# A change to a kernel

A Trainium2 kernel in Tile. Each change is traced through the code before it is run; then its result is given, and at the end why.

## The inputs

From the reference program:

~~~python
D_MODEL = 1024
BATCH = 1
SEQ = 256
DEPTH = 2
HEAD_DIM = 64
DIL_GROUPS = ((128, 1), (512, 4), (2048, 16))
HEADS_PER_DIL_GROUP = 4
N_HEADS_A = HEADS_PER_DIL_GROUP * len(DIL_GROUPS)
N_HEADS_B = 6
N_HEADS_C = 6
N_HEADS = N_HEADS_A + N_HEADS_B + N_HEADS_C
MIX_WIDTH = N_HEADS * HEAD_DIM
WIDTH_A = HEADS_PER_DIL_GROUP * HEAD_DIM
WIDTH_B = N_HEADS_B * HEAD_DIM
WIDTH_C = N_HEADS_C * HEAD_DIM
ROPE_DIM = HEAD_DIM // 4
ROPE_THETA = 500000.0
MOBA_BLOCK = 256
MOBA_TOPK = 3
MOBA_QCHUNK = 32
SB_QBLOCK = 128
D_FF = 4 * D_MODEL
N_BRANCHES = 3
NORM_EPS = 1e-6
IN_COLS = 3 * MIX_WIDTH + N_BRANCHES * D_MODEL
GRID_W = 64
CTX_LEN = 256
MIX_WIDTH_2 = D_MODEL
GROUP_WIDTH = MIX_WIDTH_2 // 2
N_Q_HEADS = GROUP_WIDTH // HEAD_DIM
N_KV_HEADS = N_Q_HEADS // 4
KV_WIDTH = N_KV_HEADS * HEAD_DIM
HYENA_WIDTH = GROUP_WIDTH
HYENA_ORDER = 2
HYENA_SHORT_CONV = 3
HYENA_EMB = 33
HYENA_HIDDEN = 64
HYENA_DECAY_TARGET = 1e-2
HYENA_SHORT_DECAY_PCT = 0.3
Q_BLOCK = 128
def setup_inputs(seed=0):
    out = dict(first_inputs(seed))
    for name, value in second_inputs(seed + 1).items():
        if name != "x":
            out[name + "_2"] = value
    return out
def setup_inputs(seed=0):
    import zlib
    import numpy as np
    out = dict(_drawn_inputs(seed))
    spreads = {}
    factors = {'glob_q_norm_2': 8.0,
     'glob_k_norm_2': 8.0,
     'hy_conv_b_2': 2.932,
     'win_q_norm_2': 8.0,
     'win_k_norm_2': 8.0,
     'win_sink_2': 8.0,
     'nat_q_norm_2': 8.0,
     'nat_k_norm_2': 8.0,
     'nat_rpb_2': 36.111}
    for name, (base, spread) in spreads.items():
        noise = np.random.default_rng([zlib.crc32(name.encode()), seed]).standard_normal(out[name].shape)
        drawn = base * np.exp(spread * noise) if base else spread * noise
        out[name] = jnp.asarray(drawn.astype(out[name].dtype))
    for name, factor in factors.items():
        out[name] = (out[name] * factor).astype(out[name].dtype)
    return out
~~~

## The kernel

This version passes the check below. Parts that the changes do not touch are left out, as marked.

~~~python
import functools
import math
from contextlib import ExitStack
import numpy as np
import concourse.bass as bass
import concourse.tile as tile
from concourse import mybir
F32 = mybir.dt.float32
F32R = mybir.dt.float32r
AF = mybir.ActivationFunctionType
ALU = mybir.AluOpType
PSUM = bass.MemoryType.PSUM
P = 128
T = 256
D = 1024
NCH = D // P
EPS = 1e-6
NEG = -1e30
def _rope1():
    inv = np.exp(np.float32(-math.log(500000.0)) * np.arange(0, 16, 2, dtype=np.float32) / np.float32(16)).astype(np.float32)
    ang = np.arange(T, dtype=np.float32)[:, None] * inv[None, :]
    cos, sin = np.cos(ang).T.astype(np.float32), np.sin(ang).T.astype(np.float32)
    c, s = np.ones((P, T), np.float32), np.zeros((P, T), np.float32)
    for h in (0, 64):
        c[h:h + 8], c[h + 8:h + 16] = cos, cos
        s[h:h + 8], s[h + 8:h + 16] = -sin, sin
    return c, s
# ... lines 28 to 32 left out
    add = lambda m: np.where(m, 0.0, NEG).astype(np.float32)
# ... lines 34 to 39 left out
    kk = np.arange(P)
    tri = -(kk[:, None] >= kk[None, :]).astype(np.float32)
    parts = {
        "ident": np.eye(P, dtype=np.float32),
        "mean": np.full((P, P), 1.0 / D, np.float32),
        "tri": tri,
        "neg1": np.full((P, P), -1.0, np.float32),
        "ropec": rc, "ropes": rs,
# ... lines 48 to 52 left out
MAGIC = 12582912.0
SIN = [(-1.0) ** i / math.factorial(2 * i + 1) for i in range(10)]
TWO_PI = (6.28125, 0.0019353071795864769)
HYPOS = 33
SHUF8 = [i ^ 8 if i < 16 else i for i in range(32)]
QK_A = [("q", 0), ("q", 1), ("q", 2), ("q", 3), ("q", 4), ("q", 5), ("k", 0), ("k", 1), ("k", 2), ("k", 3), ("k", 4), ("k", 5)]
QK_B = [("q", 6), ("q", 7), ("k", 6), ("k", 7), ("q", 8), ("k", 8)]
QK_C = [("q", 9), ("q", 10), ("k", 9), ("k", 10), ("q", 11), ("k", 11)]
QK_ORDER = QK_A + QK_B + QK_C
GATE_ORDER = [b * 8 + 2 * i + j for i in range(4) for b in range(3) for j in range(2)]
HYPOS = 33
PERM = np.concatenate([np.arange(64) + 64 * h for p in range(4) for h in (p, p + 4)])
def _consts2():
    t = np.arange(T)
    row, col = (t // 64).astype(np.float32), (t % 64).astype(np.float32)
# ... lines 68 to 111 left out
def _fm_tiles(w):
    k, f = w.shape
    return w.reshape(k // P, P, f // P, P).transpose(2, 1, 0, 3).reshape(f // P, P, k)
def _tm_tiles(w, n, m=2):
    f = w.shape[1]
    return w.reshape(NCH // m, m, P, f // n, n).transpose(3, 0, 2, 1, 4).reshape(f // n, NCH // m, P, m * n)
# ... lines 118 to 140 left out
    at = lambda names, sizes: dict(zip(names, np.cumsum((0,) + sizes)))
    off = at(("aq", "ak", "av", "hu", "ag", "hg"), (512, 128, 128, 1536, 512, 512))
# ... lines 143 to 145 left out
    off = at(("wq", "wk", "wv", "nq", "nk", "nv", "wg", "ng"), (512, 128, 128, 512, 512, 512, 512, 512))
# ... lines 147 to 169 left out
    row, cl = t // 64, t % 64
# ... lines 171 to 178 left out
class _K:
    NU = {"u": 36, "v": 16}
    def __init__(self, tc, ctx, ins):
        self.tc, self.nc, self.ins = tc, tc.nc, ins
        pool = lambda n, **kw: ctx.enter_context(tc.tile_pool(name=n, bufs=1, **kw))
        self.res, self.wp, self.up, self.tp = pool("res"), pool("w"), pool("u"), pool("t")
        self.ps = pool("ps", space=PSUM)
        self.log_table, self.tanhs = None, []
        self.pending, self.rate = [], 1
        self.flows, self.tail = [], None
    def psum(self, tag="mm"):
        return self.ps.tile([P, 512], F32, name="ps_" + tag, tag=tag, bufs={"mm": 3, "s": 2, "n": 1, "t": 1, "o": 1}[tag])
    def u(self, name, dtype=F32, tag="u"):
        return self.up.tile([P, 512], dtype, name=name, tag=tag, bufs=self.NU[tag])
    def pair(self, name, tag="u"):
        t = self.u(name, F32R, tag)
        return t[:, :T], t[:, T:]
    def parts(self, name):
        return self.u(name, F32R), self.u(name, F32R)
    def t2(self, name, dtype=F32, tag="q"):
        return self.tp.tile([P, 512], dtype, name=name, tag="t2" + tag, bufs={"a": 8, "q": 4, "h": 4}[tag])
    def t1(self, name, cols=T, tag="q"):
        if cols != T:
            return self.tp.tile([P, cols], F32, name=name, tag=f"t{cols}", bufs=24)
        return self.tp.tile([P, T], F32, name=name, tag="t1" + tag, bufs={"a": 2, "q": 4}[tag])
    def tmp(self, name, cols):
        return self.t1(name) if cols == T else self.t2(name)
    def load(self, src, name="c", tag="u"):
        t = self.u(name, tag=tag)
        t = t[:src.shape[0], :src.shape[1]]
        self.nc.sync.dma_start(t, src)
        return t
    def behind(self, ins, after):
        for i in after:
            self.tc.add_manual_dep(ins.ins, i.ins.name, mybir.DependencyInfo(mybir.DependencyClass.NoSync, mybir.DependencyReason.DATA),
                                   reason="order on an engine")
        return ins
    def table(self, after=(), name="natural_log_exp_and_others"):
        return self.behind(self.nc.scalar.preload_act_table_set(name), after)
    def split(self, hi, lo, v):
        self.nc.scalar.copy(hi, v)
        self.nc.vector.tensor_sub(lo, v, hi)
    def raw(self, src, n=1024, pieces=1):
        t = self.wp.tile([P, 1024], F32, name="raw", tag="raw", bufs=5)
        for i in range(pieces):
            s = slice(i * n // pieces, (i + 1) * n // pieces)
            self.nc.sync.dma_start(t[:, s], src[:, s])
        return t[:, :n]
    def weights(self, src, n=1024, pool=False, pieces=1):
        raw = self.raw(src, n, pieces)
        hi = self.wp.tile([P, 1024], F32R, name="hi", tag="hi", bufs=3)
        lo = self.wp.tile([P, 1024], F32R, name="lo", tag="lo", bufs=3)
        for i in range(pieces):
            s = slice(i * n // pieces, (i + 1) * n // pieces)
            self.nc.scalar.copy(hi[:, s], raw[:, s])
            (self.nc.gpsimd if pool else self.nc.vector).tensor_sub(lo[:, s], raw[:, s], hi[:, s])
        for _ in range(self.rate):
            if self.pending:
                self.pending.pop(0)()
        return hi, lo
    def pause(self, n=1):
        while n and self.flows:
            if next(self.flows[0], self) is self:
                self.flows.pop(0)
            else:
                n -= 1
    def drain(self, n=100):
        for flow in self.flows[:n]:
            for _ in flow:
                pass
        self.flows = self.flows[n:]
    def settle(self):
        if self.tail:
            fn, self.tail = self.tail, None
            fn()
    def stream(self, srcs, first=(), depth=1, pool=()):
        ahead = list(first)
        for i, src in enumerate(srcs):
            ahead.append(self.weights(src, pool=i in pool, pieces=2 if first and not i else 1))
            if len(ahead) > depth:
                yield ahead.pop(0)
        yield from ahead
    def mm3(self, out, w, x, start, stop):
        mm = self.nc.tensor.matmul
        (wh, wl), (xh, xl) = w, x
        mm(out, wh, xh, start=start, stop=False)
        mm(out, wh, xl, start=False, stop=False)
        mm(out, wl, xh, start=False, stop=stop)
    def fm(self, *args):
        _run(self.fmg(*args))
    def fmg(self, out, w, at, acts, start=True, stop=True):
        hi, lo = w
        n = len(acts)
        for c in range(n):
            s = slice((at + c) * P, (at + c + 1) * P)
            self.mm3(out, (hi[:, s], lo[:, s]), acts[c], start and c == 0, stop and c == n - 1)
            if c % 4 == 3:
                yield
    def tm(self, srcs, n, h, emit):
        acc = [self.psum() for _ in range(2)]
        for c2, src in enumerate(srcs):
            hi, lo = self.weights(src, 2 * n)
            for t, p in enumerate(acc):
                s = slice(t * P, (t + 1) * P)
                for c in (2 * c2, 2 * c2 + 1):
                    cs = slice((c % 2) * n, (c % 2 + 1) * n)
                    xh, xl = h[c]
                    self.mm3(p[:, :n], (xh[:, s], xl[:, s]), (hi[:, cs], lo[:, cs]), c == 0, c == NCH - 1)
                yield
        for t, p in enumerate(acc):
            emit(t, p[:, :n])
    def rsqrt(self, r, v, t):
        nc = self.nc
        self.last_ln = nc.scalar.activation(r, v, AF.Ln, bias=self.eps[:v.shape[0]])
        if self.log_table:
            self.behind(self.last_ln, [self.log_table])
        nc.scalar.activation(r, r, AF.Exp, scale=-0.5)
        nc.vector.scalar_tensor_tensor(t, v, EPS, r, op0=ALU.add, op1=ALU.mult)
        nc.vector.scalar_tensor_tensor(t, t, -0.5, r, op0=ALU.mult, op1=ALU.mult)
        nc.vector.scalar_tensor_tensor(r, t, 1.5, r, op0=ALU.add, op1=ALU.mult)
    def acc(self):
        return _Squares(self)
    def rstd(self, acc):
        p = self.psum("n")
        acc.mean(p[:, :T])
        r = self.tp.tile([P, T], F32, name="rstd", tag="rstd", bufs=3)
        self.rsqrt(r, p[:, :T], self.t1("nt"))
        return r
    def sigmoids(self, pairs):
        nc = self.nc
        with self.tc.issue_after(self.last_exp.ins):
            done = [nc.scalar.activation(out, x, AF.Sigmoid) for out, x in pairs]
        self.table(done)
    def exp(self, *args, **kw):
        self.last_exp = self.nc.scalar.activation(*args, **kw)
    def exp_rows(self, sb, mn, scale, src=None):
        ls = self.t1("ls", 1)
        self.exp(sb, sb if src is None else src, AF.Exp, scale=scale, bias=mn, accum_out=ls)
        return ls
class _Squares:
    def __init__(self, k):
        self.k, self.sum = k, k.tp.tile([P, T], F32, name="acc", tag="acc", bufs=2)
    def add(self, c, x, g=1.0):
        nc = self.k.nc
        if c == 0:
            nc.scalar.activation(self.sum, x, AF.Square, scale=g)
            return
        sq = self.k.tp.tile([P, T], F32, name="sq", tag="sq", bufs=2)
        nc.scalar.activation(sq, x, AF.Square, scale=g)
        if c == NCH - 1:
            self.last = sq
        else:
            nc.gpsimd.tensor_add(self.sum, self.sum, sq)
    def mean(self, p):
        for i, a in enumerate((self.sum, self.last)):
            self.k.nc.tensor.matmul(p, self.k.mean, a, start=i == 0, stop=i == 1)
    def mean_tok(self, p, t):
        for i, a in enumerate((self.sum, self.last)):
            self.k.nc.tensor.matmul(p, a[:, t * P:(t + 1) * P], self.k.mean[:, :2], start=i == 0, stop=i == 1)
def _run(pieces):
    for _ in pieces:
        pass
def _flow(parts):
    tail = None
    for part in parts:
        while True:
            try:
                next(part)
            except StopIteration as e:
                if tail:
                    tail()
                tail = e.value
                break
            if tail:
                tail()
                tail = None
            yield
    if tail:
        tail()
def _cut(parts, i):
    return tuple(t[:, i * T:(i + 1) * T] for t in parts)
def _bc(ap, n):
    return ap[:, None, :].to_broadcast([P, n, ap.shape[-1]])
def _v3(t):
    return t.rearrange("p (a b) -> p a b", b=T)
def _half(half):
    return slice(half * 64, half * 64 + 64)
WARM = 13
DEPTH = 2
POOL = (4, 7, 10)
PP = [((), ()), ((1,), ()), ((), (1,)), (1,), (), (), ()]
PA = [1, 1, 2, 1, 3, 1]
PB = [1, 2, 1, 2, 1]
def block1(k, x, first, layers=(0, 1), fill=None):
    nc, ins = k.nc, k.ins
    g1 = k.g1
    def gx(c, gi):
        g = g1[:, gi * 8 + c:gi * 8 + c + 1]
        hi, lo = k.pair("h")
        nc.scalar.activation(hi, x[c], AF.Copy, scale=g)
        nc.vector.scalar_tensor_tensor(lo, x[c], g, hi, op0=ALU.mult, op1=ALU.subtract)
        return hi, lo
    h = []
    for c in range(NCH):
        if c % 2 == 0 and k.start:
            k.start.pop(0)()
        h.append(gx(c, 2 * layers[0]))
    acc = None
    for l in layers:
        rstd = rtok = None
        qkt, vt, oT = {}, {}, []
        ct = [k.load(ins["c1"][:, 256 + 512 * i:768 + 512 * i], "c1") for i in range(5)]
        rope_ = ct[0]
        maska = (ct[1][:, :384], (ct[2], ct[3][:, :T]))
        maskb = (ct[1][:, 384:], (ct[3][:, T:],))
        maskc, tri = ct[4][:, :384], ct[4][:, 384:]
        def rstd_tok():
            p = k.psum("n")
            for t in range(2):
                acc.mean_tok(p[:, 2 * t:2 * t + 2], t)
            r = k.t1("rtok", 4)
            k.rsqrt(r, p[:, :4], k.t1("ntok", 4))
            return r
        late = []
        def qk_block(b, rope):
            nonlocal acc
            p = k.psum()
            for f in range(2):
                yield from k.fmg(p[:, f * T:(f + 1) * T], next(wqk), 0, h)
            if acc is None:
                acc = k.acc()
                for c in range(NCH):
                    acc.add(c, x[c])
            def post():
                out = k.u("qk")
                if rope:
                    t, sh = k.t2("qs"), k.t2("sh")
                    nc.vector.stream_shuffle(sh, p, SHUF8)
                    nc.vector.tensor_tensor(_v3(t), _v3(p), _bc(rope_[:, :T], 2), op=ALU.mult)
                    nc.vector.tensor_tensor(_v3(sh), _v3(sh), _bc(rope_[:, T:], 2), op=ALU.mult)
                    nc.vector.tensor_add(out, t, sh)
                else:
                    nc.vector.tensor_tensor(_v3(out), _v3(p), _bc(rstd, 2), op=ALU.mult)
                for f in range(2):
                    qkt[QK_ORDER[2 * b + f]] = out[:, f * T:(f + 1) * T]
            if b > 1:
                post()
                return
            late.append(post)
            def posts():
                nonlocal rstd, rtok
                rstd, rtok = k.rstd(acc), rstd_tok()
                nc.vector.tensor_tensor(_v3(rope_), _v3(rope_), _bc(rstd, 2), op=ALU.mult)
                late[0]()
                k.pending.insert(0, late[1])
            return posts if b else None
        def v_group(n):
            def emit(t, p):
                v = k.u("v")[:, :384]
                nc.scalar.activation(v, p, AF.Copy, scale=rtok[:, 2 * t:2 * t + 1])
                vt[n, t] = v
            yield from k.tm([ins["wv"][l, n, i] for i in range(4)], 384, h, emit)
        def pv(o, heads, pT, start, stop):
            for t in range(2):
                for half in range(2):
                    n, off = divmod(heads[half], 6)
                    out, p = (o[_half(half), P * t:T], pT[half][:, T * t:T * t + T - P * t])
                    nc.tensor.matmul(out, vt[n, t][:, off * 64:off * 64 + 64], p, start=start and t == 0, stop=stop and t == 1)
        def softmax_pair(hs, masks):
            ng = len(hs[0])
            prob = []
            for qt in range(2):
                nk = (qt + 1) * P
                sbs = [[k.t2("sb", tag="a")] + ([k.t1("sb", tag="a")] if ng * nk > 512 else []) for _ in range(2)]
                prev = [1e30, 1e30]
                per = 512 // nk
                for i, g in enumerate(range(0, ng, per)):
                    n = min(ng - g, per)
                    sp = [k.psum("s") for _ in range(2)]
                    for j in range(n):
                        for half in range(2):
                            hd, ps = hs[half][g + j], _half(half)
                            nc.tensor.matmul(sp[half][:, j * nk:(j + 1) * nk], qkt["q", hd // 2][ps, qt * P:(qt + 1) * P],
                                             qkt["k", hd // 2][ps, :nk], start=True, stop=True)
                    mask = masks[1][i] if qt else masks[0]
                    for half in range(2):
                        mn = k.t1("mn", 1)
                        nc.vector.tensor_tensor_reduce(out=sbs[half][i][:, :n * nk], in0=sp[half][:, :n * nk], in1=mask, scale=-0.125,
                                                       scalar=prev[half], op0=ALU.add, op1=ALU.min, accum_out=mn)
                        prev[half] = mn
                    if g + per < ng:
                        k.pause(PA[0])
                for half in range(2):
                    sb = [s[:, :min(512, ng * nk - 512 * i)] for i, s in enumerate(sbs[half])]
                    ls = [k.exp_rows(s, prev[half], -1.0) for s in sb]
                    if len(sb) > 1:
                        nc.vector.tensor_add(ls[0], ls[0], ls[1])
                    nc.vector.reciprocal(ls[0], ls[0])
                    for s in sb:
                        nc.vector.tensor_scalar(s, s, ls[0], None, op0=ALU.mult)
                    prob.append(sb)
                k.settle()
                k.pause(PA[1 + qt])
            o = k.psum("o")
            for g in range(ng):
                pT = []
                for half in range(2):
                    tp = k.psum("tn"[half])
                    p0, p1 = prob[half], prob[2 + half]
                    nc.tensor.transpose(tp[:, :P], p0[0][:, g * P:(g + 1) * P], k.ident)
                    nc.tensor.transpose(tp[:, P:T], p1[g // 2][:, g % 2 * T:g % 2 * T + P], k.ident)
                    nc.tensor.transpose(tp[:, T:T + P], p1[g // 2][:, g % 2 * T + P:(g % 2 + 1) * T], k.ident)
                    pT.append(k.t2("pT", tag="a"))
                    nc.scalar.copy(pT[half][:, :384], tp[:, :384])
                k.pause(PA[3])
                if g < ng - 1:
                    pv(o, [hs[half][g] for half in range(2)], pT, g == 0, False)
            def tail():
                pv(o, [hs[half][ng - 1] for half in range(2)], pT, ng == 1, True)
                output(o)
            k.tail = tail
        def stick_pair(hds):
            sps, aa, ze = [k.psum("s") for _ in range(2)], [], []
            for t in range(2):
                for half in range(2):
                    ps, hd = _half(half), hds[half]
                    q, kk = qkt["q", hd // 2][ps], qkt["k", hd // 2][ps]
                    nc.tensor.matmul(sps[half][:, t * T:(t + 1) * T - P * t], kk[:, t * P:(t + 1) * P], q[:, t * P:], start=True, stop=True)
            for half in range(2):
                z, e = (k.t2(n, tag="a")[:, :384] for n in ("z", "e"))
                nc.vector.scalar_tensor_tensor(z, sps[half][:, :384], 0.125, maskc, op0=ALU.mult, op1=ALU.add)
                nc.scalar.activation(e, z, AF.Abs)
                nc.scalar.activation(e, e, AF.Exp, scale=-1.0)
                nc.scalar.activation(e, e, AF.Ln, bias=1.0)
                nc.vector.scalar_tensor_tensor(e, z, 0.0, e, op0=ALU.max, op1=ALU.add)
                ze.append((z, e))
            k.settle()
            k.pause(PA[4])
            for half, (z, e) in enumerate(ze):
                a = k.t2("a", tag="a")[:, :384]
                lp = k.psum("tn"[half])
                nc.tensor.matmul(lp[:, :T], tri, e[:, :T], start=True, stop=False)
                nc.tensor.matmul(lp[:, P:T], k.neg1, e[:, T:T + P], start=False, stop=True)
                nc.tensor.matmul(lp[:, T:T + P], tri, e[:, T:T + P], start=True, stop=True)
                nc.vector.tensor_add(a, lp[:, :384], z)
                k.exp(a, a, AF.Exp)
                aa.append(a)
            k.pause(PA[5])
            def tail():
                o = k.psum("o")
                pv(o, hds, aa, True, True)
                output(o)
            k.tail = tail
        def output(o):
            hi, lo = k.pair("oT", "v")
            k.split(hi, lo, o[:, :T])
            oT.append((hi, lo))
        gates = {}
        def gate(b):
            p = k.psum()
            for f in range(2):
                yield from k.fmg(p[:, f * T:(f + 1) * T], k.weights(ins["wg"][l, 2 * b + f]), 0, h)
            gt = k.u("gt")
            nc.vector.tensor_tensor(_v3(gt), _v3(p), _bc(rstd, 2), op=ALU.mult)
            gates[b % 3, b // 3] = gt
        wqk = k.stream([ins["wqk"][l, i] for i in range(len(first), 12)], first, DEPTH, POOL)
        first = ()
        _run(_flow([qk_block(b, True) for b in range(6)] + [v_group(0), v_group(1)]))
        wqk = k.stream([ins["wqk"][l, i] for i in range(12, 18)])
        k.flows = [_flow([qk_block(b, True) for b in range(6, 9)] + [v_group(2)])]
        for p in range(2):
            softmax_pair([[g * 4 + 2 * p + half for g in range(3)] for half in range(2)], maska)
        k.drain()
        wqk = k.stream([ins["wqk"][l, i] for i in range(18, 24)])
        k.flows = [_flow([qk_block(b, False) for b in range(9, 12)] + [v_group(3)])]
        for p in range(6, 9):
            softmax_pair([[2 * p], [2 * p + 1]], maskb)
# ... lines 556 to 560 left out
        k.drain()
        k.sigmoids([(g, g) for _, g in sorted(gates.items(), key=lambda i: i[0][::-1])] + (fill(l, 0) if fill else []))
        mg = []
        def split_mg(m):
            for f in range(2):
                hi, lo = k.pair("mg")
                k.split(hi, lo, m[:, f * T:(f + 1) * T])
                mg.append((hi, lo))
        for b in range(4):
            ws = [k.weights(ins["wo"][l, 2 * b + f]) for f in range(2)]
            if b:
                split_mg(m)
            m = k.t2("m")
            for i, (c0, n) in enumerate(((0, 2), (2, 3), (5, 3))):
                p = k.psum(("mm", "s", "mm")[i])
                for f in range(2):
                    k.fm(p[:, f * T:(f + 1) * T], ws[f], c0, oT[c0:c0 + n])
                t = k.t2("mt") if i else m
                nc.vector.tensor_mul(t, p, gates[i, b])
                if i:
                    nc.gpsimd.tensor_add(m, m, t)
        h = []
        acc = k.acc()
        early = []
        for c in range(2):
            early.append((k.psum(), k.weights(ins["wo"][l, 8 + c])))
            k.fm(early[c][0][:, :T], early[c][1], 0, mg[:6], True, False)
        split_mg(m)
        for c in range(NCH):
            if c < 2:
                p, w = early[c]
                k.fm(p[:, :T], w, 6, mg[6:], False, True)
            else:
                p = k.psum()
# ... lines 595 to 599 left out
        for hf in range(2):
            u = []
            for b in range(8 * hf, 8 * hf + 8):
# ... lines 603 to 609 left out
                if fill:
                    fill(l, 1)
                r, uh, ul = k.t2("r"), k.u("uh", F32R, "v"), k.u("ul", F32R, "v")
                nc.scalar.activation(r, p, AF.Relu)
                nc.vector.tensor_mul(r, r, r)
                k.split(uh, ul, r)
                for f in range(2):
                    s = slice(f * T, (f + 1) * T)
                    u.append((uh[:, s], ul[:, s]))
            if hf:
                h = []
                if l == layers[-1]:
                    acc2 = k.acc()
            for c in range(NCH):
# ... lines 624 to 631 left out
                if hf:
                    if l != layers[-1]:
                        h.append(gx(c, 2 * l + 2))
                    acc.add(c, x[c])
                    if l == layers[-1]:
                        acc2.add(c, x[c], g1[:, 32 + c:33 + c])
    if fill:
# ... lines 639 to 641 left out
    if fill:
        gg = k.res.tile([P, NCH], F32, name="gg")
# ... lines 644 to 648 left out
        rr = k.tp.tile([P, T], F32, name="rstd", tag="rstd", bufs=3)
        k.rsqrt(rr, v, k.t1("nt"))
        nc.vector.tensor_mul(rr, rr, rf)
        hx = modulate(k, x, lambda c: gg[:, c:c + 1], lambda c: k.ada[:, 0, c, 0:1], rr, 2)
    def finish(after=()):
        for c in range(NCH):
            k.behind(nc.vector.scalar_tensor_tensor(x[c], x[c], g1[:, 32 + c:33 + c], rf, op0=ALU.mult, op1=ALU.mult), after)
    if fill:
        return hx, finish
    finish()
def ada(k):
    nc, ins, g2 = k.nc, k.ins, k.g2
    sc = k.res.tile([P, NCH, 2], F32, name="sc")
    e = k.res.tile([P, NCH, 2], F32, name="sce")
    b = k.res.tile([P, 2, 24], F32, name="bada")
    out = k.res.tile([P, 2, 24, 2], F32, name="adaT")
# ... lines 665 to 668 left out
    groups = [[(l, s) for s in range(4)] for l in range(2)] + [[(l, s) for l in range(2) for s in (4, 5)]]
    for i, group in enumerate(groups):
        ps = k.psum("o")
        for c in range(NCH):
            raws = [k.raw(ins["wada"][i, c, :, 1024 * n:1024 * n + 1024]) for n in range(2)]
            for g in range(4):
                nc.tensor.matmul(ps[32 * g:32 * g + 2, :], sc[:, c, :], raws[g // 2][:, 512 * (g % 2):512 * (g % 2) + 512],
                                 start=c == 0, stop=c == NCH - 1)
            if c < NCH - 1:
                yield
        rows = k.t2("rows")
        nc.gpsimd.memset(rows, 0.0)
        tp = k.psum("o")
        for g in range(4):
            r = slice(32 * g, 32 * g + 2)
            nc.scalar.copy(rows[r, :], ps[r, :])
        for j in range(4):
            nc.tensor.transpose(tp[:, j * P:(j + 1) * P], rows[:, j * P:(j + 1) * P], k.ident)
        tv = tp.rearrange("p (a b) -> p a b", b=P)
        for g, (l, s) in enumerate(group):
            nc.vector.tensor_tensor(out[:, l, 4 * s:4 * s + 4, :], tv[:, :, 32 * g:32 * g + 2],
                                    b[:, l, 4 * s:4 * s + 4, None].to_broadcast([P, 4, 2]), op=ALU.add)
# ... lines 691 to 696 left out
def hyena_spectra(k, spec):
# ... lines 698 to 728 left out
    ny = k.res.tile([P, 4], F32, name="ny")
    nyr = k.res.tile([P, 4], F32R, name="nyr")
# ... lines 731 to 787 left out
def context(k):
    nc, ins = k.nc, k.ins
    cx = []
    for c in range(0, NCH, 2):
        t = k.u("cx")
        nc.sync.dma_start(_v3(t), ins["ctx"][:, c:c + 2])
        cx += [t[:, :T], t[:, T:]]
    return cx
# ... lines 796 to 798 left out
    def chunk(c):
        hi, lo = h[c]
        t = k.t1("mt")
        nc.vector.scalar_tensor_tensor(t, xs[c], scale(c), r, op0=ALU.mult, op1=ALU.mult)
        nc.scalar.activation(hi, t, AF.Identity, bias=shift(c))
        nc.vector.scalar_tensor_tensor(lo, t, shift(c), hi, op0=ALU.add, op1=ALU.subtract)
# ... lines 805 to 812 left out
def modnorm(k, xs, l, j, rate=0):
    acc = k.acc()
    for c in range(NCH):
        acc.add(c, xs[c])
    adc = lambda which: lambda c: k.ada[:, l, 8 * which + c, j:j + 1]
    return modulate(k, xs, adc(1), adc(0), k.rstd(acc), rate)
def block2(k, x, spec):
# ... lines 820 to 823 left out
    g8 = k.res.tile([P, 22], F32, name="g8")
    nc.vector.tensor_scalar(g8, g2[:, :22], 0.125, None, op0=ALU.mult)
    nsink = k.res.tile([P, 8], F32, name="nsink")
# ... lines 827 to 829 left out
    def proj(src, b, hs, pool=()):
        ws = [k.weights(src[2 * b + f], pool=f in pool) for f in range(2)]
        out = []
        for h in hs:
            p = k.psum()
            for f in range(2):
                yield from k.fmg(p[:, f * T:(f + 1) * T], ws[f], 0, h)
            out.append(p)
        return out
# ... lines 839 to 856 left out
    def silu2(p, tanh):
        out = k.u("sg")
        k.tanhs.append(k.behind(nc.scalar.activation(out, p, AF.Tanh, scale=0.5), [tanh]))
        nc.vector.scalar_tensor_tensor(out, out, 1.0, p, op0=ALU.add, op1=ALU.mult)
        return [out[:, :T], out[:, T:]]
    def values(p, tag="u"):
        vf, out = k.t1("vf"), k.u("vt", tag=tag)
        nc.scalar.copy(vf, p)
        def later():
            tp = k.psum("n")
            for t in range(2):
                nc.tensor.transpose(tp[:, t * P:(t + 1) * P], vf[:, t * P:(t + 1) * P], k.ident)
            nc.scalar.copy(out[:, :T], tp[:, :T])
        return [out[:, :P], out[:, P:T]], later
    def attend(out, q, keys, vs, mask=None, sc=None):
        nk = sum(a[0].shape[-1] for a in keys)
        n0 = keys[0][0].shape[-1] if mask else 0
        nt = nk // P
        pT = [[k.t2("pT", tag="a") for _ in range(nt // 2)] for _ in range(2)]
# ... lines 876 to 911 left out
        for t in range(2):
            for half in range(2):
# ... lines 914 to 918 left out
                k.pause(PB[2])
        def tail():
            o = k.psum("o")
            for i in range(nt):
                for half in range(2):
                    nc.tensor.matmul(o[_half(half), :T], vs[half][i][:, :64], _v3(pT[half][i // 2])[:, i % 2, :], start=i == 0, stop=i == nt - 1)
            nc.scalar.copy(out, o[:, :T])
        k.tail = tail
    def attend_pairs(fn, out, start=0, stop=2):
        for i in range(start, stop):
            os_ = k.u("os", tag="v")
            for f in range(2):
                out.append(os_[:, f * T:(f + 1) * T])
                fn(out[-1], 2 * i + f)
    def gated(o, sg, out):
        y = k.t1("y")
        nc.vector.scalar_tensor_tensor(y, sg, 0.5, o, op0=ALU.mult, op1=ALU.mult)
        hi, lo = k.pair("y")
        k.split(hi, lo, y)
        out.append((hi, lo))
    def project_out(y, j, xx):
        for c in range(NCH):
            p = k.psum()
            k.fm(p[:, :T], k.weights(ins["wo2"][0, c]), 0, y)
            nc.vector.scalar_tensor_tensor(xx[c], p[:, :T], adc(0, 2, c, j), xx[c], op0=ALU.mult, op1=ALU.add)
    def tables():
        fw, gi = (k.u("fwh", F32R), k.u("fwl", F32R)), [(k.u("gih", F32R), k.u("gil", F32R)) for _ in range(2)]
        k.split(*fw, k.raw(ins["hfw"], 512))
        raw = k.raw(ins["hgi"])
        for i in range(2):
            k.split(*gi[i], raw[:, 512 * i:512 * i + 512])
        return fw, gi
    vs, qs, os_, kt, parts = [None, None], [[], []], [[], []], k.parts("kall"), {}
    def kv(s):
        p, = yield from proj(ins["w2e"], 6, hs[s:s + 1], PP[0][s])
        vs[s], values_ = values(p[:, T:])
        norm = qknorm(p[:, :T], T, "gk", s == 1, False, _cut(kt, s))
        def later():
            values_()
            norm()
        return later
    def query(s, b):
        p, = yield from proj(ins["w2e"], 7 + b, hs[s:s + 1], PP[1][s])
        q = k.parts("q")
        qs[s] += [_cut(q, 0), _cut(q, 1)]
        return qknorm(p, 512, "gq", s == 1, True, q)
# ... lines 965 to 977 left out
    class Conv:
        def __init__(self, s, o):
            self.s, self.o = s, o
        def front(self):
            self.sides = []
            for half, op in enumerate((ALU.add, ALU.subtract)):
                e = k.t2("he", tag="h")
                for i in range(2):
                    z = _v3(parts[self.s, self.o, i])
                    nc.vector.tensor_tensor(e[:, i * T:(i + 1) * T].rearrange("p (a b) -> p a b", a=2), z[:, :, :P], z[:, :, 255:127:-1], op=op)
                tp = k.psum("tn"[half])
                for c in range(4):
                    nc.tensor.transpose(tp[:, c * P:(c + 1) * P], e[:, c * P:(c + 1) * P], k.ident)
                eh, el = k.u("eh", F32R, "v"), k.u("el", F32R, "v")
                k.split(eh, el, tp)
                self.sides.append((eh, el))
        def middle(self):
            Ae, Ao, Be, Bo, Ny = sp[self.o]
            self.Y = []
            for cols, ms in ((((0, 0), (1, 2)), (Ae, Be, Ny)), (((1, 3), (0, 1)), (Ao, Bo, Ao))):
                zp = []
                for side, col in cols:
                    q = k.psum("s")
                    w = slice(P * col, P * col + P)
                    k.mm3(q, (fw[0][:, w], fw[1][:, w]), self.sides[side], True, True)
                    zp.append(q)
                for m0, m1, op in ((ms[0], ms[1], ALU.subtract), (ms[1], ms[2], ALU.add)):
                    t0, t1 = k.t2("h0", tag="h"), k.t2("h1", tag="h")
                    nc.vector.tensor_mul(t0, zp[0], m0)
                    nc.vector.tensor_mul(t1, zp[1], m1)
                    nc.vector.tensor_tensor(t0, t0, t1, op=op)
                    yh, yl = k.u("Yh", F32R, "v"), k.u("Yl", F32R, "v")
                    k.split(yh, yl, t0)
                    self.Y.append((yh, yl))
                k.pause(PB[3])
        def back(self):
            s, o = self.s, self.o
            for i in range(2):
                out = k.psum("o")
                for c in (2 * i, 2 * i + 1):
                    w = slice(c * P, c * P + P)
                    for n, (yh, yl) in enumerate(self.Y):
                        gh, gl = gi[n // 2]
                        g = slice(T * (n % 2), T * (n % 2) + T)
                        k.mm3(out[:, (c % 2) * T:(c % 2) * T + T], (yh[:, w], yl[:, w]), (gh[:, g], gl[:, g]), n == 0, n == 3)
                nc.vector.tensor_mul(parts[s, o + 1, i], out, parts[s, o + 1, i])
    hx, finish = (yield) or (None, None)
    hs = [k.hc, hx or modnorm(k, x, 0, 0)]
    _run(_flow([kv(0)] + [query(0, b) for b in range(2)]))
    k.flows = [_flow([kv(1)] + [query(1, b) for b in range(2)])]
    for s in range(2):
# ... lines 1029 to 1033 left out
        v = vs[0] + vs[1] if s else vs[0]
        vh = [[a[:, _half(half)] for a in v] for half in range(2)]
        attend_pairs(lambda o, pr: attend(o, qs[s][pr], keys, vh), os_[s])
    k.pause()
    k.settle()
# ... lines 1039 to 1041 left out
    def spectra(o):
        ts = [k.t2("spec", tag="a") for _ in range(5)]
        for i, t in enumerate(ts):
            nc.sync.dma_start(t, spec[o][:, i, :])
        sp.append(ts)
    def gates(b):
        for s, p in enumerate((yield from proj(ins["w2e"], 9 + b, hs, PP[3] if b == 0 else ()))):
            for f, g in enumerate(silu2(p, tanh)):
                gated(os_[s][2 * b + f] if b < 2 else parts[s, 2, b - 2][:, f * T:(f + 1) * T], g, ys[s])
    ys = [[], []]
    convs = [Conv(s, o) for o in range(2) for s in (1, 0)]
    k.flows = [_flow([hyena_in(b) for b in (4, 5)])]
    spectra(0)
    for i, conv in enumerate(convs):
        if i == 2:
            k.drain()
# ... lines 1058 to 1073 left out
    band = k.load(ins["band"], "band")
    kw, vw = k.parts("kw"), [None, None]
    q, sg, os_, kn, vn = {}, [], [], {}, {}
    def queries(b, g, eighth):
        p, = yield from proj(ins["w2o"], b, [hx], PP[4] if b < 5 else PP[5])
        t = k.parts("q")
        for f in range(2):
            q[2 * (b - 3) + f] = _cut(t, f)
        return qknorm(p, 512, g, eighth, True, t)
    def window():
        todo = []
        for s, p in enumerate((yield from proj(ins["w2o"], 0, hs, PP[4]))):
            vw[1 - s], values_ = values(p[:, T:], "v")
            todo += [values_, qknorm(p[:, :T], T, "wk", s == 1, False, _cut(kw, 1 - s))]
        return lambda: [f() for f in todo[::2] + todo[1::2]]
    def near_keys(b):
        todo = []
        for s, p in enumerate((yield from proj(ins["w2o"], 1 + b, hs, PP[6]))):
            kn[b, s] = k.parts("kn")
            todo.append(qknorm(p, 512, "nk", False, False, kn[b, s]))
        return lambda: [f() for f in todo]
    def near_values(b):
        ws = [k.weights(ins["w2v"][b, i]) for i in range(2)]
        for s in range(2):
            p = k.psum()
            for t in range(2):
                for c in range(NCH):
                    hi, lo = ws[c // 4]
                    cs = slice((c % 4) * T, (c % 4 + 1) * T)
                    xh, xl = hs[s][c]
                    ts = slice(t * P, (t + 1) * P)
                    k.mm3(p[:, t * T:(t + 1) * T], (xh[:, ts], xl[:, ts]), (hi[:, cs], lo[:, cs]), c == 0, c == NCH - 1)
                    if c % 4 == 3:
                        yield
            vn[b, s] = k.u("vn", tag="v")
            nc.scalar.copy(vn[b, s], p)
    def neighbours(o, pr):
        bias = [k.load(ins["rpb"][2 * pr + half], "rpb", "v") for half in range(2)]
        b = pr // 2
        at = [(2 * pr + half) % 4 * 64 for half in range(2)]
        attend(o, q[4 + pr], [_cut(kn[b, s], pr % 2) for s in (1, 0)],
               [[vn[b, s][:, t * T + a:t * T + a + 64] for s in (1, 0) for t in range(2)] for a in at], bias)
    def gate(b):
        p, = yield from proj(ins["w2o"], 7 + b, [hx])
        sg.extend(silu2(p, tanh))
    def project(at):
        y = []
        for c in range(at, at + 4):
            gated(os_[c], sg[c], y)
        for c in range(NCH):
            p = k.psum()
            yield from k.fmg(p[:, :T], k.weights(ins["wo2"][1, c, :, at * P:(at + 4) * P], 4 * P), 0, y)
            nc.vector.scalar_tensor_tensor(x[c], p[:, :T], adc(1, 2, c, 0), x[c], op0=ALU.mult, op1=ALU.add)
    _run(_flow([queries(3 + b, "wq", True) for b in range(2)] + [window(), near_keys(0)]))
    vh = [[v[:, _half(half)] for v in vw[0] + vw[1]] for half in range(2)]
    k.flows = [_flow([queries(5, "nq", False), near_values(0), near_keys(1), queries(6, "nq", False)])]
    attend_pairs(lambda o, pr: attend(o, q[pr], [_cut(kw, 0), _cut(kw, 1)], vh, [band, band], 2 * pr), os_)
    k.drain()
    tanh = k.table([k.last_ln], "exp_and_others")
    k.flows = [_flow([near_values(1)]), _flow([gate(b) for b in range(4)] + [project(0)])]
    attend_pairs(neighbours, os_, 0, 1)
    if len(k.flows) > 1:
        k.drain(1)
    attend_pairs(neighbours, os_, 1, 2)
    k.pause(2)
    k.settle()
    k.drain()
    _run(project(4))
def _program(tc, ins, out, stop=7):
    nc = tc.nc
    with ExitStack() as ctx:
        k = _K(tc, ctx, ins)
        k.table()
        k.neg1 = k.res.tile([P, P], F32, name="neg1")
        nc.gpsimd.memset(k.neg1, -1.0)
        p = k.psum("o")
        for _ in range(WARM):
            nc.tensor.matmul(p[:, :P], k.neg1, k.neg1, start=True, stop=True)
        k.g1 = k.res.tile([P, 40], F32, name="g1")
        nc.scalar.dma_start(k.g1, ins["g1"])
        x = [k.res.tile([P, T], F32, name=f"x{c}") for c in range(NCH)]
        raw = k.wp.tile([P, 1024], F32, name="raw", tag="raw", bufs=5)
        hi = k.wp.tile([P, 1024], F32R, name="hi", tag="hi", bufs=3)
        lo = k.wp.tile([P, 1024], F32R, name="lo", tag="lo", bufs=3)
        cut = [slice(0, 256), slice(256, 512), slice(512, 1024)]
        for c in range(NCH):
            (nc.scalar if c % 2 else nc.sync).dma_start(x[c], ins["x"][:, c])
            if c in (0, 1, 3):
                at = cut[(0, 1, None, 2)[c]]
                nc.sync.dma_start(raw[:, at], ins["wqk"][0, 0, :, at])
        first = [(hi, lo)]
        k.start = [functools.partial(k.split, hi[:, at], lo[:, at], raw[:, at]) for at in cut]
        im = k.res.tile([P, 2 * P], F32, name="im")
        k.pending.append(lambda: nc.sync.dma_start(im, ins["c1"][:, :2 * P]))
        k.ident, k.mean = im[:, :P], im[:, P:]
        k.eps = k.res.tile([P, 1], F32, name="eps")
        nc.gpsimd.memset(k.eps, EPS)
        bo = k.res.tile([P, 2 * P], F32, name="bo")
        k.g2 = k.res.tile([P, 78], F32, name="g2")
        k.blk, k.ones = bo[:, :P], bo[:, P:]
        dp = ctx.enter_context(tc.tile_pool(name="dp", bufs=1, space=bass.MemoryType.DRAM))
        spec = [dp.tile([P, 5, 512], F32, name=f"spec{o}") for o in range(2)]
        steps, more = ada(k), hyena_spectra(k, spec)
        calls = 0
        def rest():
            yield from steps
            k.hc = modnorm(k, context(k), 0, 1, 1)
        def fill(l, at):
            nonlocal calls
            if at == 0:
                if l == 0:
                    nc.sync.dma_start(bo, ins["blk"])
                    nc.sync.dma_start(k.g2, ins["g2"])
                return next(steps) if l == 0 else []
            if at == 1:
                calls += 1
                if l == 0 or calls % 2 == 0:
                    next(more, None)
                if calls % 2:
                    next(left if l else steps, None)
            if (l, at) == (1, 3):
                _run(left)
                _run(more)
# ... lines 1197 to 1201 left out
        if stop & 4:
            if not stop & 2:
                k.last_exp = nc.scalar.activation(k.neg1[:, :1], k.neg1[:, :1], AF.Copy)
                k.sigmoids(fill(0, 0))
                fill(1, 3)
# ... lines 1207 to 1213 left out
def kernel(**inputs):
    import concourse.bacc as bacc
    from concourse.bass_utils import run_bass_kernel_spmd
    arrays = _layout(inputs)
    nc = bacc.Bacc("TRN2", target_bir_lowering=False, num_devices=1)
    ins = {n: nc.dram_tensor(n, a.shape, mybir.dt.from_np(a.dtype), kind="ExternalInput").ap() for n, a in arrays.items()}
    out = nc.dram_tensor("out_0_dram", (P, NCH, T), F32, kind="ExternalOutput").ap()
    with tile.TileContext(nc) as tc:
        _program(tc, ins, out)
    r = run_bass_kernel_spmd(nc, [arrays], core_ids=[0])
    got = np.asarray(r.results[0]["out_0_dram"])
    return np.ascontiguousarray(got.transpose(2, 1, 0)).reshape(1, T, D)
~~~

## The check

Each version is built for the chip and then run in the instruction-level simulator with its race detector on. The run must end, and the outputs must be finite and agree with the reference within bounds. A version can fail by a data race, a semaphore race, a deadlock, NaN or inf, wrong values, a read of memory that it has not written, or a refusal by the build. The simulator fills memory that was never written with NaN and refuses most reads of bytes that still belong to an earlier tile. Tile gives a tile its slot at its first write; tiles of one tag take their slots in the order in which the code first writes them, while other ready work may be reordered; a deadlock over slots is found when the kernel is built.

## Change 1, to the kernel above

~~~diff
--- before.py
+++ after.py
@@ -341,6 +341,7 @@
 def _flow(parts):
     tail = None
     for part in parts:
+        n = 0
         while True:
             try:
                 next(part)
@@ -349,7 +350,8 @@
                     tail()
                 tail = e.value
                 break
-            if tail:
+            n += 1
+            if tail and n == TAIL:
                 tail()
                 tail = None
             yield
@@ -367,6 +369,7 @@
 DEPTH = 2
 POOL = (4, 7, 10)
 PP = [((), ()), ((1,), ()), ((), (1,)), (1,), (), (), ()]
+TAIL = 1
 PA = [1, 1, 2, 1, 3, 1]
 PB = [1, 2, 1, 2, 1]
 def block1(k, x, first, layers=(0, 1), fill=None):
@@ -391,7 +394,9 @@
         rope_ = ct[0]
         maska = (ct[1][:, :384], (ct[2], ct[3][:, :T]))
         maskb = (ct[1][:, 384:], (ct[3][:, T:],))
-        maskc, tri = ct[4][:, :384], ct[4][:, 384:]
+        maskc = ct[4][:, :384]
+        if l == layers[0]:
+            nc.scalar.copy(k.tri, ct[4][:, 384:])
         def rstd_tok():
             p = k.psum("n")
             for t in range(2):
@@ -442,8 +447,7 @@
             for t in range(2):
                 for half in range(2):
                     n, off = divmod(heads[half], 6)
-                    out, p = (o[_half(half), P * t:T], pT[half][:, T * t:T * t + T - P * t])
-                    nc.tensor.matmul(out, vt[n, t][:, off * 64:off * 64 + 64], p, start=start and t == 0, stop=stop and t == 1)
+                    nc.tensor.matmul(o[_half(half), P * t:T], vt[n, t][:, off * 64:off * 64 + 64], pT[half][t], start=start and t == 0, stop=stop and t == 1)
         def softmax_pair(hs, masks):
             ng = len(hs[0])
             prob = []
@@ -488,8 +492,9 @@
                     nc.tensor.transpose(tp[:, :P], p0[0][:, g * P:(g + 1) * P], k.ident)
                     nc.tensor.transpose(tp[:, P:T], p1[g // 2][:, g % 2 * T:g % 2 * T + P], k.ident)
                     nc.tensor.transpose(tp[:, T:T + P], p1[g // 2][:, g % 2 * T + P:(g % 2 + 1) * T], k.ident)
-                    pT.append(k.t2("pT", tag="a"))
-                    nc.scalar.copy(pT[half][:, :384], tp[:, :384])
+                    pt = k.t2("pT", tag="a")
+                    nc.scalar.copy(pt[:, :384], tp[:, :384])
+                    pT.append((pt[:, :T], pt[:, T:384]))
                 k.pause(PA[3])
                 if g < ng - 1:
                     pv(o, [hs[half][g] for half in range(2)], pT, g == 0, False)
@@ -498,31 +503,44 @@
                 output(o)
             k.tail = tail
         def stick_pair(hds):
-            sps, aa, ze = [k.psum("s") for _ in range(2)], [], []
+            sps = [k.psum("s") for _ in range(2)]
             for t in range(2):
+                n = T - P * t
                 for half in range(2):
                     ps, hd = _half(half), hds[half]
                     q, kk = qkt["q", hd // 2][ps], qkt["k", hd // 2][ps]
-                    nc.tensor.matmul(sps[half][:, t * T:(t + 1) * T - P * t], kk[:, t * P:(t + 1) * P], q[:, t * P:], start=True, stop=True)
-            for half in range(2):
-                z, e = (k.t2(n, tag="a")[:, :384] for n in ("z", "e"))
-                nc.vector.scalar_tensor_tensor(z, sps[half][:, :384], 0.125, maskc, op0=ALU.mult, op1=ALU.add)
+                    nc.tensor.matmul(sps[t][:, half * n:half * n + n], kk[:, t * P:(t + 1) * P], q[:, t * P:], start=True, stop=True)
+            z0, e0, ze = (k.t2(n, tag="a") for n in ("z", "e", "ze"))
+            zs, es, parts = (z0, ze[:, :T]), (e0, ze[:, T:]), []
+            for t, (z, e) in enumerate(zip(zs, es)):
+                n = T - P * t
+                mask = maskc[:, t * T:t * T + n][:, None, :].to_broadcast([P, 2, n])
+                halves = lambda x: x[:, :2 * n].rearrange("p (a b) -> p a b", a=2)
+                nc.vector.scalar_tensor_tensor(halves(z), halves(sps[t]), 0.125, mask, op0=ALU.mult, op1=ALU.add)
                 nc.scalar.activation(e, z, AF.Abs)
                 nc.scalar.activation(e, e, AF.Exp, scale=-1.0)
                 nc.scalar.activation(e, e, AF.Ln, bias=1.0)
                 nc.vector.scalar_tensor_tensor(e, z, 0.0, e, op0=ALU.max, op1=ALU.add)
-                ze.append((z, e))
+                if t:
+                    both = k.t2("eb", F32R, "a")
+                    parts.append((both[:, :T], both[:, T:]))
+                else:
+                    parts.append((k.t2("eh", F32R, "a"), k.t2("el", F32R, "a")))
+                k.split(*parts[t], e)
             k.settle()
             k.pause(PA[4])
-            for half, (z, e) in enumerate(ze):
-                a = k.t2("a", tag="a")[:, :384]
-                lp = k.psum("tn"[half])
-                nc.tensor.matmul(lp[:, :T], tri, e[:, :T], start=True, stop=False)
-                nc.tensor.matmul(lp[:, P:T], k.neg1, e[:, T:T + P], start=False, stop=True)
-                nc.tensor.matmul(lp[:, T:T + P], tri, e[:, T:T + P], start=True, stop=True)
-                nc.vector.tensor_add(a, lp[:, :384], z)
-                k.exp(a, a, AF.Exp)
-                aa.append(a)
+            lps = [k.psum("tn"[t]) for t in range(2)]
+            mm = nc.tensor.matmul
+            for i in range(2):
+                mm(lps[0], k.tri, parts[0][i], start=i == 0, stop=False)
+            for i in range(2):
+                mm(_v3(lps[0])[:, :, P:], k.neg1r, parts[1][i], start=False, stop=i == 1)
+            for i in range(2):
+                mm(lps[1][:, :T], k.tri, parts[1][i], start=i == 0, stop=i == 1)
+            for z, lp in zip(zs, lps):
+                nc.vector.tensor_add(z, lp[:, :z.shape[-1]], z)
+                k.exp(z, z, AF.Exp)
+            aa = [[z[:, half * n:half * n + n] for z, n in zip(zs, (T, P))] for half in range(2)]
             k.pause(PA[5])
             def tail():
                 o = k.psum("o")
@@ -1144,8 +1162,10 @@
     with ExitStack() as ctx:
         k = _K(tc, ctx, ins)
         k.table()
+        k.tri, k.neg1r = (k.res.tile([P, P], F32R, name=n) for n in ("tri", "neg1r"))
         k.neg1 = k.res.tile([P, P], F32, name="neg1")
         nc.gpsimd.memset(k.neg1, -1.0)
+        nc.gpsimd.tensor_copy(k.neg1r, k.neg1)
         p = k.psum("o")
         for _ in range(WARM):
             nc.tensor.matmul(p[:, :P], k.neg1, k.neg1, start=True, stop=True)
~~~

### Trace

1. The hunks, in order.
- `_flow`: adds counter `n`; the tail fires when `n == TAIL`.
- `TAIL = 1`: new constant.
- `block1` constants: `tri` becomes the resident tile `k.tri`, copied by ScalarE from `ct[4][:, 384:]` in the first layer.
- `pv`: takes `pT[half][t]` instead of slicing.
- `softmax_pair`: `pT` holds `(pt[:, :T], pt[:, T:384])`, tag "t2a".
- `stick_pair`: PSUM "s" tiles are indexed by key block `t` instead of `half`; new "t2a" tiles z, e, ze, eh, el, eb; fp32r matmuls into PSUM "t" and "n"; `aa` is cut from `z0` and `ze`.
- `_program`: `k.tri`, `k.neg1r` as F32R [128,128]; GpSimd `tensor_copy(k.neg1r, k.neg1)`.

2. `_flow`. `n` is reset per part and equals 1 after the first successful `next`, so a pending tail fires at the first yield, as before. A part that ends at once still meets `if tail: tail()` in the `except` branch. The emitted order is unchanged.

3. `pv` slices. Old `pT[half][:, T*t:T*t+T-P*t]` gives 0:256 for t=0 and 256:384 for t=1. The new tuple gives `[:, :256]` and `[:, 256:384]`, both inside the `pt[:, :384]` copy. Outputs are `o[.., 0:256]` and `o[.., 128:256]`, so widths 256 and 128 agree.

4. Who writes `k.tri` and `k.neg1r`? `nc.scalar.copy(k.tri, ct[4][:, 384:])` runs at `l == layers[0]`, before the first `stick_pair`; the source is 128 columns, loaded by `k.load`. `k.neg1r` is copied after the memset, and Tile tracks that read. The `neg1[:, :1]` Copy later keeps its value. ScalarE writing F32R occurs in `split`, GpSimd writing F32R in `weights(pool=True)`; the values 0 and -1 survive rounding. Added SBUF is 2 × 512 bytes per partition; the total cannot be formed from the printed lines.

5. Score matmuls, old mapping. `sps[half]` received both `t`; the operands are `qkt[...][ps]` with `ps = _half(half)`, partitions 0:64 or 64:128. So each PSUM tile was written from a single partition range of the operands.

6. Score matmuls, new mapping, run by hand.
- t=0, n=256, half 0: out `sps[0][:, 0:256]`, lhsT `kk[0:64, 0:128]`, rhs `q[0:64, 0:256]`.
- t=0, half 1: out `sps[0][:, 256:512]`, lhsT and rhs on partitions 64:128.
- t=1, n=128, half 0: out `sps[1][:, 0:128]`, partitions 0:64.
- t=1, half 1: out `sps[1][:, 128:256]`, partitions 64:128.
Each `sps` tile is [128,512] fp32, 2 KiB per partition, one bank. All four outputs cover partitions 0:128, all four quadrants.

7. Do consecutive matmuls now write one bank from different row tiles? The Trainium skill, "TensorE: Matmul & The Clock Gate", states that the row of the tile position follows the operands' SBUF start partition, and that matmuls in distinct row groups run concurrently, starting a few nanoseconds apart. K is 64, so half 0 sits at row 0 and half 1 at row 64. The two t=0 matmuls are adjacent on TensorE, and both land in the bank of `sps[0]`; the t=1 pair does the same in `sps[1]`.

8. Is that overlap legal? The Trainium skill, "PSUM — Partial Sum Buffer", states that different row tiles cannot access one bank at the same time, that software must synchronise them, and that such writes into one bank × quadrant were measured to raise the collision error at four or more fp32 columns per matmul. Here the widths are 256 and 128; disjoint columns do not help.

9. Does any line order them? Two TensorE instructions in Tile get queue order only, and the remedy it expects is one PSUM tile per row tile. Program order of starts and ends does not prevent overlap in time. The loop holds no `k.behind`, no wait and no instruction between half 0 and half 1. `softmax_pair` writes `sp[half]`, one tile per half, and `pv` varies only the output partitions (column tiles) with K=128. The new loop is the one place where a bank takes two row tiles, and nothing separates them. This is a PSUM bank conflict on every call of `stick_pair`.

10. Written-bits at the scores. The half 1 `start=True` clears the bits of the bank but not half 0's data; nothing accumulates there afterwards, so the values read by `halves(sps[t])` are intact once the writes land.

11. Mask and views. t=0: `maskc[:, 0:256]` broadcast to [128,2,256], `halves` over 512 columns. t=1: `maskc[:, 256:384]` to [128,2,128], `halves` over columns 0:256, all written in step 6. `halves` is used inside the trip that defines `n`. One PSUM input per VectorE instruction. Shapes agree; mask contents come from `_consts1`, partly left out.

12. Cumulative sums. `lps[0]`: `tri` × eh with start (512 columns, bits set), then × el adds. `_v3(lps[0])[:, :, P:]` addresses columns 128:256 and 384:512, queries 128..255 of each half; `parts[1][i]` holds half 0 in 0:128 and half 1 in 128:256, in that order, and the bits are set, so it adds. The output is [128,2,128] against a moving operand of [128,256]: element counts match; whether the builder accepts the differing dims is not shown. `lps[1][:, :256]`: start, then add, in its own bank "n". The sums equal the old ones with `e` split in hi and lo.

13. `aa`. `aa[half][0] = z0[:, half*256:+256]`, `aa[half][1] = ze[:, half*128:+128]`, both written by the in-place `tensor_add` and `exp`. These match what `pv` expects.

14. Slots of "t2a", 8 in all. One call takes z0, e0, ze, eh, el, eb: 6. The previous call's z0 and ze stay live until `k.settle()` emits its tail: 6 + 2 = 8. The tail's `pv` depends on nothing in the new call, and earlier eh, el, eb, e0 are released by instructions emitted earlier. Coming from `softmax_pair`, two `pT` tiles are held: again 8. The count is tight but holds. The calling lines 556 to 560 are left out. PSUM tags keep 3+2+1+1+1 = 8 banks.

15. Weighing. `_flow`, `pv`, the constants, the arithmetic and the slots close in steps 2 to 4 and 10 to 14. The mismatch of dims in step 12 is a possible refusal at build that the printed lines cannot settle. The fault of step 9 is certain on every schedule: `nc.tensor.matmul(sps[t][:, half * n:half * n + n], ...)` puts row tiles 0 and 64 back to back into one bank. The forecast is a PSUM bank conflict at the first `stick_pair` of the first layer.

Verdict before the run: it fails with a data race (chance of passing: 14 in 100).

### Result

The version failed with a data race.

~~~text
PsumBankConflict: PSUM bank conflict (core 0): PE WRITE(ps_s_1705) and the earlier PE WRITE(ps_s_1705) both use PSUM bank 5, partitions 0-31, and nothing orders them: the earlier instruction is PE instruction #910 and engine PE is only synchronized with PE instructions through #873. PSUM collision: two Tensor Engine matmuls from different row tiles (stationary operands at SBUF partitions 0 and 64, tiling mode 64x128) write the same PSUM bank quadrant (partitions 0-127 and 0-127) without ordering. The PE array runs different row tiles of one tiling mode concurrently; on trn2 this is NRT error 1004 (PSUM_COLLISION) at 4 or more fp32 columns per matmul and silently wrong sums at 1-2 columns.
Prior Instruction I-1707 :  PE Matmult out=[dt.float32@ps_s_1705_set:[[512, 128], [1, 256]]] in=[dt.float32@qk_1418_set:[[512, 64], [1, 256]], dt.float32@qk_1537_set:[[512, 64], [1, 128]]] start_tensor_calc=True stop_tensor_calc=True tile_size=(64, 128) tile_position=(0, 0) 
Current Instruction I-1708 :  PE Matmult out=[dt.float32@ps_s_1705_set+256:[[512, 128], [1, 256]]] in=[dt.float32@qk_1418_set+32768:[[512, 64], [1, 256]], dt.float32@qk_1537_set+32768:[[512, 64], [1, 128]]] start_tensor_calc=True stop_tensor_calc=True tile_size=(64, 128) tile_position=(64, 0)  update:S[PE_49]+=2
~~~

## Trying a fix

Step 9 found this fault. I-1707 and I-1708 are the t=0 matmuls of half 0 and half 1: tile positions (0, 0) and (64, 0), both into ps_s_1705, columns 0:256 and 256:512. The repair is to give each row tile its own PSUM tile and still deliver the new z layout by key block.

~~~diff
--- before.py
+++ after.py
@@ -510,12 +510,12 @@
                     ps, hd = _half(half), hds[half]
                     q, kk = qkt["q", hd // 2][ps], qkt["k", hd // 2][ps]
-                    nc.tensor.matmul(sps[t][:, half * n:half * n + n], kk[:, t * P:(t + 1) * P], q[:, t * P:], start=True, stop=True)
+                    nc.tensor.matmul(sps[half][:, t * T:t * T + n], kk[:, t * P:(t + 1) * P], q[:, t * P:], start=True, stop=True)
             z0, e0, ze = (k.t2(n, tag="a") for n in ("z", "e", "ze"))
             zs, es, parts = (z0, ze[:, :T]), (e0, ze[:, T:]), []
             for t, (z, e) in enumerate(zip(zs, es)):
                 n = T - P * t
-                mask = maskc[:, t * T:t * T + n][:, None, :].to_broadcast([P, 2, n])
-                halves = lambda x: x[:, :2 * n].rearrange("p (a b) -> p a b", a=2)
-                nc.vector.scalar_tensor_tensor(halves(z), halves(sps[t]), 0.125, mask, op0=ALU.mult, op1=ALU.add)
+                ks = slice(t * T, t * T + n)
+                for half in range(2):
+                    nc.vector.scalar_tensor_tensor(z[:, half * n:half * n + n], sps[half][:, ks], 0.125, maskc[:, ks], op0=ALU.mult, op1=ALU.add)
                 nc.scalar.activation(e, z, AF.Abs)
                 nc.scalar.activation(e, e, AF.Exp, scale=-1.0)
~~~

Partitions 0:64 now feed only `sps[0]` and partitions 64:128 only `sps[1]`, so no bank takes two row tiles. Both tiles hold columns 0:256 and 256:384, and the four VectorE writes fill z0 and the first 256 columns of ze. Tiles and slots stay as they were; two VectorE instructions are added. The strided output into `lps[0]` passed the build, but its values were never compared, which is the main remaining risk. Chance of passing: 88 in 100.

The patched version passed the check.

The run confirms that the conflict is gone and that no second fault was behind it in the lines that the patch keeps, the strided output into `lps[0]` included; the patched version was not run on a chip. The patch cures the fault: each `sps` tile takes one row tile, and no order is added. It gives up the change's grouping of scores by key block in PSUM and its one VectorE instruction over both halves. The t=1 pair is mended by the same line.

## Why change 1 failed

Different row tiles of one tiling mode may not write the same bank and quadrant unsynchronized, disjoint columns included. The rule comes from the Trainium skill, "PSUM — Partial Sum Buffer". Queue order on TensorE is no such synchronization. Before the change `sps[half]` protected these lines: one tile, and so one bank, per row tile.

A chip would be harmed: that page reports error 1004 at 4 or more fp32 columns per matmul, and these write 256 and 128.

The trace in hindsight. Step 9 decided it and holds, on the hand-run of step 6 and the rule of steps 7 and 8. Its remark that the new loop is the one such place could not be read from the printed lines alone, since parts of the kernel are left out; the patched version passed with no other conflict reported.

The doubt in step 12 is settled: the build accepted `_v3(lps[0])[:, :, P:]` against a [128,256] operand, and the patched version keeps that line and passed with it. The count 6 + 2 = 8 in step 14 rested in part on the left-out calling lines; the build found no deadlock over slots. Step 11 rested on left-out lines for the mask contents, and the name `_consts1` that it gives is not printed. Its `halves` form never ran to a compared result, since the patch replaces it. The t=1 pair in `sps[1]` had the same conflict by the code; the message names only the t=0 pair, and no run tested the other alone.

To carry over. When a change re-indexes which PSUM tile a matmul with K of 64 or less writes, list for each tile the SBUF start partitions of the operands of its matmuls. Matmuls from two different row tiles of one tiling mode that write one bank and quadrant without a wait or an explicit drain between them can collide, even on disjoint columns.
